# A change to a kernel

A Trainium2 kernel in Tile. Each change is traced through the code before it is run; then its result is given, and at the end why.

## The inputs

From the reference program:

~~~python
D_MODEL = 1024
BATCH = 1
SEQ = 256
DEPTH = 2
MEM_LEN = 256
EPS = 1e-6
D_FF = 2816
CONV_WIDTH = 3
CONV_CH = D_MODEL // 2
SWA_HEADS = 8
SWA_KV_HEADS = 2
SWA_HEAD_DIM = 64
WINDOW = 128
MOBA_HEADS = 8
MOBA_KV_HEADS = 4
MOBA_HEAD_DIM = D_MODEL // MOBA_HEADS
MOBA_BLOCK = 256
MOBA_TOPK = 3
MOBA_Q_CHUNK = 16
REL_BUCKETS = 32
REL_MAX_DIST = 128
REL_HEADS = SWA_HEADS
XA_HEADS = 4
XA_HEAD_DIM = 128
XA_W = XA_HEADS * XA_HEAD_DIM
N_EVEN = (DEPTH + 1) // 2
N_ODD = DEPTH // 2
SWA_Q_W = SWA_HEADS * SWA_HEAD_DIM
SWA_KV_W = SWA_KV_HEADS * SWA_HEAD_DIM
EVEN_IN = 3 * CONV_CH + SWA_Q_W + 2 * SWA_KV_W
EVEN_MIX = CONV_CH + SWA_Q_W
MOBA_Q_W = MOBA_HEADS * MOBA_HEAD_DIM
MOBA_KV_W = MOBA_KV_HEADS * MOBA_HEAD_DIM
ODD_IN = MOBA_Q_W + 2 * MOBA_KV_W
kernel_name = 'hybrid_shortconv_swa_moba_macaron'
_drawn_inputs = setup_inputs
def setup_inputs(seed: int = 0) -> dict:
    key = jax.random.key(seed)
    ks = jax.random.split(key, 32)
    f32 = jnp.float32
    def w(k, shape, fan_in):
        return jax.random.normal(k, shape, f32) * fan_in ** -0.5
    def gain(k, shape):
        return 1.0 + 0.02 * jax.random.normal(k, shape, f32)
    return {
        'x': jax.random.normal(ks[0], (BATCH, SEQ, D_MODEL), f32),
        'mem': jax.random.normal(ks[1], (BATCH, MEM_LEN, D_MODEL), f32),
        'ffn1_norm': gain(ks[2], (DEPTH, D_MODEL)),
        'ffn1_w_gate': w(ks[3], (DEPTH, D_MODEL, D_FF), D_MODEL),
        'ffn1_w_up': w(ks[4], (DEPTH, D_MODEL, D_FF), D_MODEL),
        'ffn1_w_down': w(ks[5], (DEPTH, D_FF, D_MODEL), D_FF),
        'mix_norm': gain(ks[6], (DEPTH, D_MODEL)),
        'ev_w_in': w(ks[7], (N_EVEN, D_MODEL, EVEN_IN), D_MODEL),
        'ev_conv_w': w(ks[8], (N_EVEN, CONV_WIDTH, CONV_CH), CONV_WIDTH),
        'ev_sinks': 0.5 * jax.random.normal(ks[9], (N_EVEN, SWA_HEADS), f32),
        'ev_w_out': w(ks[10], (N_EVEN, EVEN_MIX, D_MODEL), EVEN_MIX),
        'od_w_in': w(ks[11], (N_ODD, D_MODEL, ODD_IN), D_MODEL),
        'od_w_out': w(ks[12], (N_ODD, MOBA_Q_W, D_MODEL), MOBA_Q_W),
        'rel_bias': 0.2 * jax.random.normal(ks[13], (REL_BUCKETS, REL_HEADS), f32),
        'xa_norm': gain(ks[14], (DEPTH, D_MODEL)),
        'xa_w_q': w(ks[15], (DEPTH, D_MODEL, XA_W), D_MODEL),
        'xa_w_kv': w(ks[16], (DEPTH, D_MODEL, 2 * XA_W), D_MODEL),
        'xa_w_o': w(ks[17], (DEPTH, XA_W, D_MODEL), XA_W),
        'mem_norm': gain(ks[18], (D_MODEL,)),
        'ffn2_norm': gain(ks[19], (DEPTH, D_MODEL)),
        'ffn2_w_gate': w(ks[20], (DEPTH, D_MODEL, D_FF), D_MODEL),
        'ffn2_w_up': w(ks[21], (DEPTH, D_MODEL, D_FF), D_MODEL),
        'ffn2_w_down': w(ks[22], (DEPTH, D_FF, D_MODEL), D_FF),
        'final_norm': gain(ks[23], (D_MODEL,)),
    }
def setup_inputs(seed=0):
    import zlib
    import numpy as np
    out = dict(_drawn_inputs(seed))
    spreads = {}
    factors = {'ffn1_norm': 4.157,
     'ev_sinks': 5.402,
     'xa_norm': 8.0,
     'mem_norm': 8.0,
     'ffn2_norm': 6.158,
     'final_norm': 2.901}
    for name, (base, spread) in spreads.items():
        noise = np.random.default_rng([zlib.crc32(name.encode()), seed]).standard_normal(out[name].shape)
        drawn = base * np.exp(spread * noise) if base else spread * noise
        out[name] = __import__('jax').numpy.asarray(drawn.astype(out[name].dtype))
    for name, factor in factors.items():
        out[name] = (out[name] * factor).astype(out[name].dtype)
    return out
~~~

## The kernel

This version passes the check below. Parts that the changes do not touch are left out, as marked.

~~~python
import heapq
import math
from collections import deque
from contextlib import ExitStack
from itertools import chain
import numpy as np
import concourse.bacc as bacc
import concourse.bass as bass
import concourse.tile as tile
from concourse import mybir
from concourse.bass_utils import run_bass_kernel_spmd
from concourse.masks import make_identity
# ... lines 13 to 18 left out
DRAM = bass.MemoryType.DRAM
P = 128
D = 1024
KT = D // P
S = 256
FF = 2816
FT = FF // P
# ... lines 26 to 32 left out
BLK = 8
CHUNK = 16
SIDE = 4
FIRST = KT * SIDE
STEP = S + KT + SIDE * P
NTILES = 4 * (2 * KT * FT + FT * KT) + KT * 18 + KT * KT + KT * 16 + KT * KT + 2 * (KT * 12 + 4 * KT)
CHUNKS = (NTILES - FIRST) // CHUNK
SEVEN = 12
# ... lines 41 to 50 left out
class Stream:
    AHEAD_BLOCKS = 4
    AHEAD_CHUNKS = 3
    BUFS = 5
    def __init__(self, nc, pool, first, src):
        self.nc, self.pool, self.first, self.src = nc, pool, first, src
        self.taken = 0
        self.order, self.place = [], []
        self.sums = {}
        self.raw, self.split = {}, {}
# ... lines 61 to 65 left out
        self.part = None
        self.pin = None
    def _raw(self):
        return self.pool.tile([P, CHUNK * P], F32, name="raw", bufs=4)
    def load_first(self):
        rows = []
        for k in range(KT):
# ... lines 73 to 75 left out
            cuts = (0, S + KT + P, STEP) if k == 0 else (0, STEP)
# ... lines 77 to 97 left out
    def begin(self):
# ... lines 99 to 101 left out
        hi = self.pool.tile([P, BLK * P], F32R, name="whi", bufs=self.BUFS)
        lo = self.pool.tile([P, BLK * P], F32R, name="wlo", bufs=self.BUFS)
# ... lines 104 to 107 left out
        return hi, lo, self.sums[v]() if v in ADDED else self.raw[c], left, right
    def piece(self, block, i, j):
        hi, lo, raw, left, right = block
        o = left + i * P if i < BLK // 2 else right + (i - BLK // 2) * P
        src, at = raw[:, o:o + (j - i) * P], slice(i * P, j * P)
# ... lines 113 to 123 left out
    def fill(self):
# ... lines 125 to 129 left out
        cuts = (0, BLK // 2, BLK) if self.fine else (0, BLK)
# ... lines 131 to 135 left out
    def take(self, name, layer, row, col, n=1, rows=1, other=None):
        i = self.taken
        self.taken += n
        for k in range(n if name else 0):
            at = k % 2 * P
            tile = ((name, layer, row, col + k * P, 1) if n == 1 else
                    ((name, other)[k // 2], layer, row, col + at, 1) if other else
                    (name, layer, row, col + 2 * at + k // 2, 2) if rows == 1 else
                    (name, layer, row + at, col + k // 2, 2))
            if i + k < FIRST:
                self.order.append(tile)
            else:
                v, o = divmod(i + k - FIRST, CHUNK)
                self.place.append((self.ring(v), o, tile))
        b, o = divmod(i, BLK)
        assert o + n <= BLK and n in (1, 4)
        self._load_to(self.chunk_of(b)[0] + 1 + self.AHEAD_CHUNKS)
        self._due_to(b + 1 + self.AHEAD_BLOCKS)
        while self.n_split <= b:
            self.fill()
        if self.part and self.n_split == b + 1 and o + n > BLK // 2:
            self.step()
        hi, lo = self.split[b]
        return hi[:, o * P:(o + n) * P], lo[:, o * P:(o + n) * P]
class Order:
# ... lines 161 to 164 left out
    def after(self, delay, fn, cost):
        heapq.heappush(self.tasks, (self.t + delay, self.n, fn, cost))
        self.n += 1
    def run(self, fillers):
        fillers = deque(fillers)
        while self.tasks or fillers:
            if self.tasks and self.tasks[0][0] <= self.t:
                self._task()
                continue
            ready = fillers[0][0]() if fillers else math.inf
            if ready <= self.t or (fillers and not self.tasks):
                _, fn, cost = fillers.popleft()
                self.t = max(self.t, ready if ready < math.inf else self.t)
                self.t += cost
                fn()
            elif self.tasks and self.tasks[0][0] <= ready:
                self.t = self.tasks[0][0]
                self._task()
            else:
                self.t = ready
    def _task(self):
        _, _, fn, cost = heapq.heappop(self.tasks)
# ... lines 187 to 190 left out
def paired(t):
    return t.rearrange("p (b a) -> p a b", b=2)
# ... lines 193 to 196 left out
class Split:
    def __init__(self, t):
        v = t.rearrange("p (b m a) -> p b m a", b=2, m=2)
        self.v, self.hi, self.lo = v, v[:, :, 0], v[:, :, 1]
        self.both = paired(t)
        self.high, self.low = self.both[:, :P], self.both[:, P:]
def build(nc, tc, ctx, a):
    consts = ctx.enter_context(tc.tile_pool(name="consts", bufs=1))
    wpool = ctx.enter_context(tc.tile_pool(name="wpool", bufs=1))
    act = ctx.enter_context(tc.tile_pool(name="act", bufs=1))
    psum = ctx.enter_context(tc.tile_pool(name="psum", bufs=1, space=PSUM))
    dram = ctx.enter_context(tc.tile_pool(name="dram", bufs=1, space=DRAM))
    def acc_tile():
        return psum.tile([P, 512], F32, name="acc", bufs=4)
    def sc_tile():
        return psum.tile([P, 512], F32, name="sc", bufs=2)
    def tr_tile():
        return psum.tile([P, 512], F32, name="tr", bufs=2)
# ... lines 215 to 218 left out
    def p2():
        return act.tile([P, 512], F32R, name="p2", bufs=4)
# ... lines 221 to 224 left out
    ws = Stream(nc, wpool, a["w0"], a["w"])
# ... lines 226 to 237 left out
    for _ in range(WARM):
# ... lines 239 to 252 left out
        n.waiting = []
        n.keep = keep
        return n
    def normed_tile(n, k, src, stream=None, g=None, on_dve=False):
# ... lines 257 to 262 left out
        nc.vector.scalar_tensor_tensor(x2.lo, halves(src), g, x2.hi.bitcast(F32), op0=ALU.mult, op1=ALU.subtract)
# ... lines 264 to 282 left out
    def norm_scale(n, delay=2300, unpin=False, wide=True, turn=True):
        def sums():
            pt = tr_tile()
            ms = act.tile([P, 2], F32, name="ms", bufs=2)
            for t in range(2):
                part = n.acc[:, t * P:(t + 1) * P]
# ... lines 289 to 314 left out
    def when_scaled(n, fn):
        if n.ready:
            fn()
        else:
            n.waiting.append(fn)
    def mm(ps, w, x2, start, stop):
        nc.tensor.matmul(ps, w[0], x2.both, start=start, stop=False)
        nc.tensor.matmul(ps[:, :S], w[1], x2.high, start=False, stop=stop)
    def mm_narrow(ps, w, x2, start, stop):
        nc.tensor.matmul(ps[:, :S], w[0], x2.high, start=start, stop=False)
        nc.tensor.matmul(ps[:, :S], w[0], x2.low, start=False, stop=False)
        nc.tensor.matmul(ps[:, :S], w[1], x2.high, start=False, stop=stop)
    def join(out, ps):
        nc.scalar.activation(halves(out), unpaired(ps[:, S:]), AF.Copy)
        nc.vector.tensor_tensor(halves(out), unpaired(ps[:, :S]), halves(out), op=ALU.add)
        return out
    def copied(out, ps):
        nc.scalar.activation(halves(out), unpaired(ps[:, :S]), AF.Copy)
        return out
    def group(name, layer, c, n, evac, scaled=True):
        cell = []
        def part(ks):
            def go():
                if ks[0] == 0:
                    cell.append(acc_tile())
                ps = cell[0]
                for k in ks:
                    mm_narrow(ps, ws.take(name, layer, k * P, c), n.x[k], k == 0, k == KT - 1)
                if ks[-1] == KT - 1:
                    src = unpaired(ps[:, :S])
                    if not scaled:
                        evac(src)
                        return
                    if not n.ready:
                        src = halves(w1())
                        nc.scalar.activation(src, unpaired(ps[:, :S]), AF.Copy)
                    when_scaled(n, lambda: evac(src))
            return always, go, len(ks) * 327
        return [part(range(4)), part(range(4, 8))]
    def group_tok(name, layer, c, n, evac):
        ps = []
        def part(ks):
            def go():
                if ks[0] == 0:
                    ps.extend(acc_tile() for _ in range(2))
                for k in ks:
                    wh, wl = (paired(w) for w in ws.take(name, layer, k * P, c, 4))
# ... lines 362 to 369 left out
        return [part(range(k, k + 2)) for k in range(0, KT, 2)]
    def add_to_x(j, part, nxt):
        nc.vector.tensor_tensor(halves(x[:, j]), part, halves(x[:, j]), op=ALU.add)
        normed_tile(nxt, j, x[:, j], x)
    def split_into(x2, src):
        nc.scalar.activation(x2.hi, src, AF.Copy)
        nc.vector.tensor_tensor(x2.lo, src, x2.hi.bitcast(F32), op=ALU.subtract)
        return x2
    def h_tile():
        return Split(act.tile([P, 2 * S], F32R, name="h", bufs=FT))
    def split_tile(src):
        return split_into(h_tile(), src)
    def split_all(parts):
        for hi, _, src in parts:
            nc.scalar.activation(hi, src, AF.Copy)
        for hi, lo, src in parts:
            nc.vector.tensor_tensor(lo, src, hi.bitcast(F32), op=ALU.subtract)
    def to_tokens(tok, k):
        t = act.tile([P, 2 * S], F32, name="q2", bufs=2)
        tc.keep_in_program_order(nc.vector.transpose(t.rearrange("q (a g j) -> q g a j", a=4, g=4),
                                                     x[:, k:k + 2].rearrange("p k (u a i) -> p (k u) a i", u=2, a=4)))
        tc.keep_in_program_order(nc.sync.dma_start(tok[k // 2], t))
    def placed(at):
        return [at + o // 2 + i for i, o in enumerate(PLACES)]
    def quarters(which, layer):
        at, here = placed(AT[which, layer]), RING + 2 * list(AT).index((which, layer))
        return [a["w"][c] for c in (here, here + 1, ws.ring(at[2]), ws.ring(at[4]))]
    bases = {}
    def load_bases(which, layer, pin):
        w11, w12, w21, w22 = quarters(which, layer)
        bases[which, layer] = tiles = [act.tile([P, CHUNK * P], F32, name=name, bufs=1) for name in ("k2", "bias")]
        for t, w in zip(tiles, (w11, w12)):
            ins = nc.gpsimd.dma_start(t, w)
            if pin:
                tc.keep_in_program_order(ins)
        tc.keep_in_program_order(nc.gpsimd.dma_start(tiles[1], w22, accum_op=ALU.add))
    def ffn(which, layer, n, nxt, first=False, last=False):
# ... lines 407 to 409 left out
        def turned_back(f0, s, c):
            t = act.tile([P, 8 * c * 32], F32, name=(("v", "kT", "v", "k2", "kT", "v") if sevens else ("v", "k2") * 3)[f0 // 4], bufs=1)
            to = t.rearrange("p (b u c i) -> p u c b i", b=4, u=2, c=c)
            for u in range(2):
                nc.vector.transpose(to[:, u], s[u].rearrange("p (c b j) -> p c b j", c=c, b=4))
            d = dram.tile([P, 8 * c * 32], F32, name="turn", bufs=2)
# ... lines 416 to 419 left out
            back = t.rearrange("p (a u c i) -> p c u a i", a=4, u=2, c=c)
            def split():
                for i in range(c):
                    h[f0 + i] = x2 = h_tile()
                    hi, lo = (m.rearrange("p u (a i) -> p u a i", a=4) for m in (x2.hi, x2.lo))
                    tc.keep_in_program_order(nc.scalar.activation(hi, back[:, i], AF.Copy))
                    tc.keep_in_program_order(nc.vector.tensor_tensor(lo, back[:, i], hi.bitcast(F32), op=ALU.subtract))
            pe.after({0: 34000, 4: 34000, 8: 28000, SEVEN: 30000}.get(f0, 26000) if sevens else
                     28000 if f0 < FT // 4 * 4 - 4 else 22000, split, 0)
        def rows_of(name, c, bank, evac, other=None):
            ps = []
            def part(ks):
                def go():
                    if ks[0] == 0:
                        ps.extend(bank() for _ in range(2))
                    for k in ks:
                        wh, wl = (paired(w) for w in ws.take(name, layer, k * P, c, 4, other=other))
# ... lines 437 to 445 left out
            return [part(range(k, k + 2)) for k in range(0, KT, 2)]
        def hidden(f0):
            state = {}
            def r(u):
                return n.rcol[:, u:u + 1]
            def gated(ps):
                state["s"] = [w2() for _ in range(2)]
                for u in range(2):
                    nc.scalar.activation(state["s"][u], ps[u], AF.Silu, scale=r(u))
            def product(ps):
                for u, t in enumerate(state["s"]):
                    nc.vector.scalar_tensor_tensor(t, ps[u], r(u), t, op0=ALU.mult, op1=ALU.mult)
                turned_back(f0, state["s"], 4)
            def both(ps):
                ts = [w2()[:, :S] for _ in range(2)]
                for u, t in enumerate(ts):
# ... lines 462 to 469 left out
        def seven(f0, at):
            w11, w12, w21, w22 = quarters(which, layer)
            at = placed(at)
            for i, name in enumerate((gate, up)):
                for p in range(4):
                    for k in range(4):
                        ws.place.append((RING + 2 * list(AT).index((which, layer)) + i, 4 * p + k,
# ... lines 477 to 479 left out
            def add(t, w):
                tc.keep_in_program_order(nc.gpsimd.dma_start(t, w, accum_op=ALU.add))
                done.append(id(t))
# ... lines 483 to 490 left out
            def scaled(k):
                if k % 2 == 0:
                    sides["x", k // 2] = act.tile([P, 2, S], F32, name="p2", bufs=4)
                tc.keep_in_program_order(nc.scalar.activation(sides["x", k // 2][:, k % 2], x[:, k], AF.Copy,
                                                              scale=col(n.key, k)))
            def side(i):
                sides["t", i] = t = w2()
                for j in range(2):
                    at = slice(2 * j, 2 * j + 2)
                    k0, k1, q0, q1 = (sides["x", j + 2 * q][:, :, u * P:(u + 1) * P] for q in range(2) for u in range(2))
                    ahead = sides["t", 2 * (i - 2)].rearrange("p (k s) -> p k s", k=4)[:, at] if i > 1 else None
                    x0, x1, op = ((k0, k1, ALU.subtract), (q1, k1, ALU.subtract),
                                  (q1, ahead, ALU.add), (q0, ahead, ALU.subtract))[i]
                    out = t.rearrange("p (k s) -> p k s", k=4)[:, at]
                    tc.keep_in_program_order(nc.vector.tensor_tensor(out, x0, x1, op=op))
                hi, lo = (act.tile([P, 512], F32R, name="h", bufs=FT) for _ in range(2))
                nc.scalar.activation(hi, t, AF.Copy)
                nc.vector.tensor_tensor(lo, t, hi.bitcast(F32), op=ALU.subtract)
                for p in range(4):
                    sides[p, i] = [m[:, p * P:(p + 1) * P] for m in (hi, lo)]
            for k in range(KT):
                pe.after(4000+1000*k, lambda k=k: scaled(k), 0)
            for i, d in enumerate((13000,17500,22000,26500)):
                pe.after(d, lambda i=i: side(i), 0)
# ... lines 515 to 520 left out
            def product(left, evac, name=None, row=0):
                def go():
                    ps = tr_tile()
                    for p in range(4):
                        wh, wl = (paired(w) for w in ws.take(name, layer, row + p * P, f0 * P, 4))
# ... lines 526 to 532 left out
            def part(q, u):
# ... lines 534 to 537 left out
            def q1(ps):
                nc.scalar.activation(keep("q1"), ps, AF.Copy)
                add(one, w12)
            def q7(ps):
                nc.scalar.activation(keep("q7"), ps, AF.Copy)
                add(two, w11)
                pe.after(18000, lambda: add(two, w21), 0)
            def q5(ps):
                nc.scalar.activation(keep("q5"), ps, AF.Copy)
                add(one, w22)
            def q3(ps):
                nc.scalar.activation(keep("q3"), ps, AF.Copy)
# ... lines 550 to 553 left out
            def q6(ps):
                u2, u3, t = kept["q1"], kept["q7"], kept["q5"]
                tt(u2, u2, ps, op=ALU.subtract)
                tt(u3, u3, u2, op=ALU.add)
                tt(u2, u2, t, op=ALU.add)
                stt(t, t, -1.0, u3, op0=ALU.mult, op1=ALU.subtract)
                tt(u2, kept["q3"], u2, op=ALU.subtract)
# ... lines 561 to 567 left out
            return [product(part(0, 0), q1), product(mixed(0), q7), product(part(1, 0), q2, gate, 4 * P),
                    product(mixed(1), q5), product(mixed(3), q3, up, 4 * P), product(mixed(2), q6),
                    product(part(1, 1), q4)]
        def have(ks):
            return lambda: math.inf if any(h[k] is None for k in ks) else 0.0
        def down(j, ks, cell):
            def go():
                if ks[0] == 0:
                    cell.append((sc_tile if j in (4, 5) else acc_tile)())
                ps = cell[0]
                ws.fine = j == KT - 1
                for k in ks:
                    w = ws.take(f"{which}_w_down", layer, k * P, j * P)
                    (mm_narrow if ws.fine else mm)(ps, w, h[k], k == 0, k == FT - 1)
                if ks[-1] == FT - 1:
                    for part in (ps[:, :S],) if ws.fine else (ps[:, :S], ps[:, S:]):
                        nc.vector.scalar_tensor_tensor(halves(x[:, j]), unpaired(part), 0.5, halves(x[:, j]),
                                                       op0=ALU.mult, op1=ALU.add)
                    normed_tile(nxt, j, x[:, j], x)
                ws.flush()
            return have(ks), go, len(ks) * 327
        def downs():
            cells = [[] for _ in range(KT)]
            cuts = (0, SEVEN, FT // 4 * 4, FT) if sevens else (0, FT // 4 * 4 - 4, FT // 4 * 4, FT)
            return ([down(j, range(*cut), cells[j]) for cut in zip(cuts, cuts[1:]) for j in range(4)] +
                    [down(j, range(FT), cells[j]) for j in range(4, KT)])
        def down_tok():
            late = 2 * (ws.BUFS - 1)
            pss, got, mean = {}, {}, [EPS, EPS]
            def part(fs, *regions):
                c = regions[0][1] // 512
                def go():
                    for f in fs:
                        if (f, c) not in got:
                            got[f, c] = ws.take(f"{which}_w_down", layer, f * P, c * 512, 4)
                        for reg in regions:
# ... lines 604 to 607 left out
                            wh, wl = (paired(w)[:, (c0 - c * 512) // 2:(c1 - c * 512) // 2] for w in got[f, c])
# ... lines 609 to 612 left out
                    if fs[-1] == FT - 1:
                        for u, c0, c1 in regions:
                            pe.after(0 if c else 15000, lambda u=u, at=slice(c0, c1), ps=pss[u, c0, c1]: evac_tok(u, at, ps), 0)
                return have(fs), go, sum(len(fs) * (c1 - c0) * 654 // 512 for _, c0, c1 in regions)
            def evac_tok(u, at, ps):
                xtok = back["y"]
# ... lines 619 to 632 left out
                cuts = (0, 384, 704, D)
                nc.scalar.activation(xtok[:, u, :cuts[1]], xtok[:, u, :cuts[1]], AF.Copy, scale=r)
                nc.scalar.dma_start(out[:, :cuts[1]], xtok[:, u, :cuts[1]])
                for i, j in zip(cuts[1:], cuts[2:]):
                    nc.vector.tensor_scalar(xtok[:, u, i:j], xtok[:, u, i:j], r, None, op0=ALU.mult)
                    nc.sync.dma_start(out[:, i:j], xtok[:, u, i:j])
            end = range(FT - late, FT)
            right = ((0, 512, D), (1, 512, 768), (1, 768, D))
            return [part(range(i, i + 2), (0, 0, 512), (1, 0, 512)) for i in range(0, FT, 2)] + [
                part(range(FT - late), *right)] + [part(end, reg) for reg in right]
        if first:
            for k in range(KT):
                pe.after(12000 + 1800 * (k // 2), lambda k=k: squares(n, k, x), 0)
        norm_scale(n, 18900 if first else 7500 if sevens else 2300, unpin=True, turn=not first, wide=False)
        if last:
            gfin = []
            tok, back = dram.tile([KT // 2, P, 2 * S], F32, name="tok"), {}
            def from_tokens():
                t = act.tile([P, 2 * D], F32, name="bias", bufs=1)
                for b in range(4):
                    tc.keep_in_program_order(nc.gpsimd.dma_start(
# ... lines 654 to 656 left out
                def natural(k):
                    y = back["y"] = back.get("y") or act.tile([P, 2, D], F32, name="k2", bufs=1)
                    for u in range(2):
                        tc.keep_in_program_order(nc.scalar.activation(
                            y[:, u, k * P:(k + 1) * P].rearrange("q (p j) -> q p j", p=4), v[:, u, k // 2, k % 2], AF.Copy))
                for k in range(KT):
                    pe.after(28000+700*k, lambda k=k: natural(k), 0)
            def last_factors():
                gfin.extend(act.tile([P, 512], F32, name="p2", bufs=4) for _ in range(2))
                src = a["final_norm"]
                for i, g in enumerate(gfin):
                    tc.keep_in_program_order(nc.sync.dma_start(
                        g, bass.AP(tensor=src.tensor, offset=src.offset + i * 512, ap=[[0, P], [1, 512]])))
            pe.after(125000, last_factors, 0)
            for k in range(0, KT, 2):
                pe.after(16000 + 9000 * (k // 2), lambda k=k: to_tokens(tok, k), 0)
            pe.after(114500, from_tokens, 0)
        at = AT.get((which, layer))
        groups = [f0 for f0 in range(0, FT, 4) if at is None or f0 != SEVEN]
        ups = [f for f0 in groups for f in hidden(f0)]
        if at is not None:
            if which == "ffn2":
                load_bases(which, layer, False)
            if not layer:
                pe.after(118000, lambda: load_bases("ffn1", 1, True), 0)
            assert ws.taken == FIRST + at * CHUNK, (ws.taken, at)
            for i, f in enumerate(seven(SEVEN, at)):
                ups.insert(PLACES[i] + i, f)
        pe.run(ups + (down_tok() if last else downs()))
    def small(name):
        return act.tile([P, 2], F32, name=name, bufs=4)
    def normalize(pr, spans, den):
        inv = small("inv")
        nc.vector.reciprocal(inv, den)
        for t, (a0, a1) in enumerate(spans):
            nc.scalar.activation(pr[:, a0:a1], pr[:, a0:a1], AF.Copy, scale=inv[:, t:t + 1])
    CAUSAL = ((0, P), (P, 3 * P))
    FULL = ((0, S), (S, 2 * S))
    def softmax(pss, bias, sink):
        pr = w2()
        neg, den = small("neg"), small("den")
        for t, (a0, a1) in enumerate(CAUSAL):
            view = halves if len(pss[t].shape) == 3 else lambda v: v
            b = bias[:, :] if t else bias[:, P:]
            nc.vector.tensor_tensor_reduce(view(pr[:, a0:a1]), pss[t], view(b), -1.0,
                                           -NEG if sink is None else sink[1], ALU.add, ALU.min, neg[:, t:t + 1])
        for t, (a0, a1) in enumerate(CAUSAL):
            nc.scalar.activation(pr[:, a0:a1], pr[:, a0:a1], AF.Exp, bias=neg[:, t:t + 1], scale=-1.0,
# ... lines 705 to 712 left out
        normalize(pr, CAUSAL, den)
        return pr
    def q2_tile():
        return Split(act.tile([P, 2 * S], F32R, name="q2", bufs=2))
    def attend_all(n, q2, k2, v2, values, done):
        state = {}
        def go_scores():
            ps = state["ps"] = sc_tile()
            for t in range(2):
                out = ps[:, t * S:(t + 1) * S]
                qh, ql = (q2.v[:, t, m] for m in range(2))
                nc.tensor.matmul(out, qh, k2.high, start=True, stop=False)
                nc.tensor.matmul(out, qh, k2.low, start=False, stop=False)
                nc.tensor.matmul(out, ql, k2.high, start=False, stop=True)
            when_scaled(n, soft)
        def soft():
            ps, pr = state["ps"], w2()
# ... lines 730 to 732 left out
            for t, (a0, a1) in enumerate(FULL):
                nc.scalar.activation(halves(pr[:, a0:a1]), unpaired(ps[:, a0:a1]), AF.Exp, bias=neg[:, t:t + 1],
# ... lines 735 to 737 left out
            for t, (a0, a1) in enumerate(FULL):
                r = inv[:, t:t + 1]
                nc.vector.reciprocal(r, den[:, t:t + 1])
                if t == 0:
                    nc.vector.tensor_scalar(pr[:, a0:a1], pr[:, a0:a1], r, None, op0=ALU.mult)
                else:
                    nc.scalar.activation(pr[:, a0:a1], pr[:, a0:a1], AF.Copy, scale=r)
            ws.step()
            state["p"] = pr
            pe.after(4300, go_turn, 450)
        def go_turn():
            if len(turned) > 1:
                pe.after(500, go_turn, 0)
                return
            turned.append(True)
            pt, pr = tr_tile(), state["p"]
            for t in range(2):
                for u in range(2):
                    at = (2 * t + u) * P
                    nc.tensor.transpose(pt[:, at:at + P], pr[:, t * S + u * P:t * S + (u + 1) * P], ident)
            hi, lo = p2(), p2()
            nc.scalar.activation(hi, pt, AF.Copy)
            nc.vector.tensor_tensor(lo, pt, hi.bitcast(F32), op=ALU.subtract)
            ws.step()
            state["pT"] = [m.rearrange("p (b u a) -> p u a b", b=2, u=2) for m in (hi, lo)]
            pe.after(2200, go_weigh, 680)
        def go_weigh():
            if values() > pe.t:
                pe.after(min(values() - pe.t, 1300), go_weigh, 0)
                return
            turned.pop()
            out = tr_tile()[:, :S]
            hi, lo = state["pT"]
            for u in range(2):
                vh, vl = v2(u)
                nc.tensor.matmul(out, vh, hi[:, u], start=u == 0, stop=False)
                nc.tensor.matmul(out, vh, lo[:, u], start=False, stop=False)
                nc.tensor.matmul(out, vl, hi[:, u], start=False, stop=u == 1)
            done(split_tile(unpaired(out)))
# ... lines 777 to 783 stand in the diff
                pe.after(400, go_turn, 0)
                return
            turned.append(True)
            first, last = tr_tile(), tr_tile()
            for s, pr in enumerate(prs):
                for to, at in ((0, 0), (1, 1)):
                    nc.tensor.transpose(first[:, s * S + to * P:s * S + (to + 1) * P], pr[:, at * P:(at + 1) * P], ident)
            for s, pr in enumerate(prs):
                nc.tensor.transpose(last[:, s * P:(s + 1) * P], pr[:, 2 * P:3 * P], ident)
            hi, lo, end = p2(), p2(), p2()
            nc.scalar.activation(hi, first, AF.Copy)
            nc.vector.tensor_tensor(lo, first, hi.bitcast(F32), op=ALU.subtract)
            end = Split(end)
            nc.scalar.activation(end.hi, halves(last[:, :S]), AF.Copy)
            nc.vector.tensor_tensor(end.lo, halves(last[:, :S]), end.hi.bitcast(F32), op=ALU.subtract)
            state["pT"] = (paired(hi), paired(lo)), (end.high, end.low)
            pe.after(1600, go_weigh, 1000)
        def go_weigh():
            turned.clear()
            out = tr_tile()
            for t, (ph, pl) in enumerate(state["pT"]):
                ps = out if t == 0 else out[:, S:]
                vh, vl = v2(t)
                nc.tensor.matmul(ps, vh, ph, start=t == 0, stop=False)
                nc.tensor.matmul(ps, vh, pl, start=False, stop=False)
# ... lines 809 to 815 stand in the diff
            ps = sc_tile()
            for t, (out, kh, kl) in enumerate(((ps[:, :P], k2.hi[:, 0], k2.lo[:, 0]), (ps[:, P:3 * P], k2.high, k2.low))):
                qh, ql = (q2.v[:, t, m] for m in range(2))
                nc.tensor.matmul(out, qh, kh, start=True, stop=False)
                nc.tensor.matmul(out, qh, kl, start=False, stop=False)
                nc.tensor.matmul(out, ql, kh, start=False, stop=True)
            prs.append(softmax([ps[:, :P], unpaired(ps[:, P:3 * P])], bias, None))
        pe.after(1400, go_scores, 680)
    def attend_two(q, k2, v2, biases, sinks, done):
        state = {}
        def go_scores():
            q2 = split_into(q2_tile(), halves(q))
            both = [sc_tile(), sc_tile()]
            for t in range(2):
                ps = both[t][:, :(t + 1) * S]
                kh, kl = (paired(k)[:, :(t + 1) * P] for k in k2)
                qh, ql = (q2.v[:, t, m] for m in range(2))
                nc.tensor.matmul(ps, qh, kh, start=True, stop=False)
                nc.tensor.matmul(ps, qh, kl, start=False, stop=False)
# ... lines 835 to 862 stand in the diff
        return fillers
    line = dram.tile([2, 8, 384], F32, name="line")
    dists = dram.tile([2, P, 8, 384], F32, name="dists")
    def make_bias(behind):
        t = act.tile([8, 768 + BUCKETS + 1], F32, name="kT", bufs=1)
        by, tab = t[:, :768], t[:, 768:]
        nc.gpsimd.tensor_copy(tab[:, :1], behind[:8, :1])
        nc.gpsimd.dma_start(tab, a["table"])
        w, near = 384, S - BUCKETS // 2
        for col, i, j in runs():
# ... lines 873 to 882 left out
    def load_bias(which):
        t = act.tile([P, 8, 256], F32, name="bias", bufs=1)
        src = bass.AP(tensor=dists.tensor, offset=dists.offset + which * P * 8 * 384 + 127,
                      ap=[[8 * 384 - 1, P], [384, 8], [1, 256]])
        tc.keep_in_program_order(nc.gpsimd.dma_start(t, src))
        return t
    made = {}
    def k_groups(name, layer, c, n, k2):
# ... lines 891 to 896 left out
        return [f for h in range(4) for f in group(name, layer, c + h * P, n, evac(h))]
    def v_group(name, layer, c, n, vh, vl):
        def evac(pss):
            for t, ps in enumerate(pss):
                r = n.rcol[:, t:t + 1]
                nc.scalar.activation(vh[:, t], ps, AF.Copy, scale=r)
                nc.vector.scalar_tensor_tensor(vl[:, t], ps, r, vh[:, t].bitcast(F32), op0=ALU.mult, op1=ALU.subtract)
        return group_tok(name, layer, c, n, evac)
    def mem_v_group(layer, half, vh, vl):
        at = slice(half * S, (half + 1) * S)
        ps = []
        def evac(t):
            r = mn.rcol[:, t:t + 1]
            nc.scalar.activation(vh[:, t, at], ps[t], AF.Copy, scale=r)
            nc.vector.scalar_tensor_tensor(vl[:, t, at], ps[t], r, vh[:, t, at].bitcast(F32), op0=ALU.mult, op1=ALU.subtract)
        def part(k0):
            def go():
                if k0 == 0:
                    ps.extend(acc_tile()[:, :S] for _ in range(2))
                w = [[paired(w) for w in ws.take("xa_w_kv", layer, k * P, 512 + half * S, 4, 2)] for k in (k0, k0 + 2)]
# ... lines 917 to 928 left out
        return [part(0), part(4)]
# ... lines 930 to 933 left out
    def kv2_tiles():
        k = act.tile([P, 4 * S], F32R, name="kT", bufs=1)
        for s in range(4):
            r = slice(64 * (1 - s % 2), 64 * (1 - s % 2) + 64)
# ... lines 938 to 940 left out
    def even_mixer(n, nxt, bias, sinks, kv2, extra):
        k2, v2 = kv2
        o = [None] * 8
        def evac_k(t):
            kT = w1()
            nc.vector.tensor_tensor(halves(kT), t, halves(n.rbc), op=ALU.mult)
            for s in range(2):
                r, at = slice(64 * s, 64 * s + 64), slice(s * S, (s + 1) * S)
                nc.scalar.activation(k2[0][r, at], kT[r], AF.Copy)
                nc.vector.tensor_tensor(k2[1][r, at], kT[r], k2[0][r, at].bitcast(F32), op=ALU.subtract)
        def evac_v(t):
            vT = w1()
            nc.vector.tensor_tensor(halves(vT), t, halves(n.rbc), op=ALU.mult)
            def go():
# ... lines 955 to 957 left out
                nc.scalar.activation(v2[0], pt[:, :S], AF.Copy)
                nc.vector.tensor_tensor(v2[1], pt[:, :S], v2[0].bitcast(F32), op=ALU.subtract)
            pe.after(800, go, 150)
        def evac_q(i):
            def fn(t):
                q = w1()
                nc.vector.scalar_tensor_tensor(halves(q), t, 64 ** -0.5, halves(n.rbc), op0=ALU.mult, op1=ALU.mult)
                attend_two(q, k2, lambda t: [v[:, t * P:(t + 1) * P] for v in v2], [bias[:, i], bias[:, i + 4]],
                           [[t[:, h:h + 1] for t in sinks] for h in (i, i + 4)], collector(o, 4 + i))
            return fn
        conv = {}
        def evac_c(c):
            def fn(t):
                conv[c] = act.tile([P, S], F32, name="cg", bufs=1)
                nc.scalar.activation(halves(conv[c]), t, AF.Copy)
            return fn
# ... lines 974 to 976 left out
        def evac_u(c):
            def fn(t):
                u = w1()
                nc.vector.tensor_tensor(halves(u), t, halves(n.rsq), op=ALU.mult)
                cv = act.tile([P, S + 2], F32, name="cv", bufs=2)
                nc.gpsimd.memset(cv[:, :2], 0.0)
                nc.gpsimd.tensor_tensor(cv[:, 2:], u, conv[c], op=ALU.mult)
                conv[c] = cv
            return fn
        def evac_b(c):
            def fn(t):
                cv = conv[c]
                taps = [col("conv", j * 4 + c) for j in range(3)]
                b = w1()
                nc.vector.tensor_tensor(halves(b), t, halves(n.rbc), op=ALU.mult)
                y = w1()
                nc.scalar.activation(y, cv[:, :S], AF.Copy, scale=taps[0])
                nc.vector.scalar_tensor_tensor(y, cv[:, 1:S + 1], taps[1], y, op0=ALU.mult, op1=ALU.add)
                nc.vector.scalar_tensor_tensor(y, cv[:, 2:S + 2], taps[2], y, op0=ALU.mult, op1=ALU.add)
                nc.vector.tensor_tensor(y, y, b, op=ALU.mult)
                collector(o, c)(split_tile(halves(y)))
                ws.flush()
# ... lines 999 to 1009 stand in the diff
    def odd_mixer(n, nxt, bias, extra):
        k2 = [h_tile() for _ in range(4)]
        vh, vl = (act.tile([P, 2, 512], F32R, name=name, bufs=1) for name in ("kT", "v"))
        o = [None] * 8
        prs = [[] for _ in range(4)]
        def evac_q(h):
            c, s = divmod(h, 2)
            def store(out):
                tiles = [h_tile() for _ in range(2)]
                split_all([(t.hi, t.lo, halves(out[:, i])) for i, t in enumerate(tiles)])
                for i, t in enumerate(tiles):
                    collector(o, 2 * c + i)(t)
            def fn(t):
                q = w1()
# ... lines 1024 to 1037 stand in the diff
        def scale():
            n.rs = small("rs")
            nc.vector.tensor_scalar(n.rs, n.rcol, 128 ** -0.5, None, op0=ALU.mult)
        def evac_q(h):
            def fn(t):
                at = slice(h * P, (h + 1) * P)
                attend_all(n, split_into(q2_tile(), t), k2[h], lambda u: (v2[:, 0, u, at], v2[:, 1, u, at]),
                           lambda: made.get((layer, h // 2), math.inf), collector(o, h))
                ws.step()
            return fn
        when_scaled(n, scale)
        norm_scale(n, wide=False, turn=False)
        ws.pin = tc.keep_in_program_order
        f = [group("xa_w_q", layer, h * P, n, evac_q(h), scaled=False) for h in range(4)]
        v = [mem_v_group(layer, i, v2[:, 0], v2[:, 1]) for i in range(2)]
        pe.run(f[0] + f[1] + v[0] + f[2] + f[3] + v[1] + out_proj("xa_w_o", layer, o, nxt, (2, 3)))
# ... lines 1054 to 1056 left out
    for k in range(KT):
# ... lines 1058 to 1060 left out
        cuts = (0, 1, SIDE) if k == 0 else (0, SIDE)
        for i, j in zip(cuts, cuts[1:]):
# ... lines 1063 to 1067 left out
    nxt = xn(("mix_norm", 0))
    early = {}
# ... lines 1070 to 1075 left out
        mem = wpool.tile([P, KT, S], F32, name="raw", bufs=4)
# ... lines 1077 to 1083 left out
    pe.after(30000, biases, 0)
    pe.after(60000, mem_scale, 0)
    pe.after(100000, lambda: early.update(bias=load_bias(0)), 0)
    ffn("ffn1", 0, n, nxt, first=True)
    bias, sinks = early["bias"], (vecs[:, VCOL["sinks"]:VCOL["sinks"] + 8], nsinks)
    def mem_keys(layer):
        k2 = act.tile([P, 4, 2 * S], F32R, name="k2", bufs=1)
        keys[layer] = [Split(k2[:, h]) for h in range(4)]
        pe.after(9000, lambda: [normed_tile(mn, k, m[:, k]) for m in [load_mem()] for k in range(KT)], 0)
        return k_groups("xa_w_kv", layer, 0, mn, keys[layer])
    keys = {}
    n, nxt = nxt, xn(("xa_norm", 0))
    even_mixer(n, nxt, bias, sinks, kv2_tiles(), mem_keys(0))
    n, nxt = nxt, xn(("ffn2_norm", 0))
    memory(0, n, nxt, keys[0])
    n, nxt = nxt, xn(("ffn1_norm", 1))
    ffn("ffn2", 0, n, nxt)
    n, nxt = nxt, xn(("mix_norm", 1))
    pe.after(114000, lambda: early.update(bias=load_bias(1)), 0)
    ffn("ffn1", 1, n, nxt)
    n, nxt = nxt, xn(("xa_norm", 1))
    odd_mixer(n, nxt, early["bias"], mem_keys(1))
    n, nxt = nxt, xn(("ffn2_norm", 1))
    memory(1, n, nxt, keys[1])
    ffn("ffn2", 1, nxt, None, last=True)
    assert len(ws.order) + len(ws.place) == NTILES, (len(ws.order), len(ws.place), NTILES)
    return ws.order, ws.place
def runs():
    n = 255 - np.arange(S)
    exact = BUCKETS // 2
    nf = np.maximum(n, 1).astype(np.float32)
    large = exact + (np.log(nf / np.float32(exact)) / np.float32(math.log(MAX_DIST / exact))
                     * np.float32(BUCKETS - exact)).astype(np.int32)
    bucket = np.where(n < exact, n, np.minimum(large, BUCKETS - 1))
    cuts = [0] + [i for i in range(1, S) if bucket[i] != bucket[i - 1]] + [S]
    return [(BUCKETS - 1 - int(bucket[i]), i, j) for i, j in zip(cuts, cuts[1:])]
def tokens_last(m):
# ... lines 1121 to 1127 stand in the diff
    a["out"] = nc.dram_tensor("out", (S, D), F32, kind="ExternalOutput").ap()
    with tile.TileContext(nc, schedule_with_timeline_sim=True) as tc, ExitStack() as ctx:
        order, place = build(nc, tc, ctx, a)
    heads = np.concatenate([np.r_[i * 64:i * 64 + 64, (i + 4) * 64:(i + 4) * 64 + 64] for i in range(4)])
    cols = np.r_[0:1536, 1536 + heads, 2048:2304]
    rows = np.r_[0:512, 512 + heads]
    w = {k: inp[k] for k in inp if "_w_" in k}
    w["ev_w_in"] = inp["ev_w_in"][:, :, cols]
    w["ev_w_out"] = inp["ev_w_out"][:, rows]
    xT = tokens_last(inp["x"][0])
# ... lines 1138 to 1143 left out
    for i, t in enumerate(order):
# ... lines 1145 to 1165 left out
~~~

## The check

Each version is built for the chip and then run in the instruction-level simulator with its race detector on. The run must end, and the outputs must be finite and agree with the reference within bounds. A version can fail by a data race, a semaphore race, a deadlock, NaN or inf, wrong values, a read of memory that it has not written, or a refusal by the build. The simulator fills memory that was never written with NaN and refuses most reads of bytes that still belong to an earlier tile. Tile gives a tile its slot at its first write; tiles of one tag take their slots in the order in which the code first writes them, while other ready work may be reordered; a deadlock over slots is found when the kernel is built.

## Change 1, to the kernel above

~~~diff
--- before.py
+++ after.py
@@ -777,7 +777,7 @@
             ws.step()
         pe.after(1000, go_scores, 680)
     turned = []
-    def weigh_two(prs, v2, store, delay):
+    def weigh_two(prs, v2, store, delay, by_dma):
         state = {}
         def go_turn():
             if turned:
@@ -809,7 +809,37 @@
                 nc.tensor.matmul(ps, vl, ph, start=False, stop=t == 1)
             store(out.rearrange("p (q s) -> p s q", s=2))
             ws.flush()
-        pe.after(delay, go_turn, 700)
+        def go_blocks():
+            state["t"] = t = act.tile([P, 6 * P], F32, name="pT", bufs=2)
+            to = t.rearrange("p (b n i) -> p n b i", b=4, n=6)
+            for s, pr in enumerate(prs):
+                for out, at in ((to[:, 2 * s:2 * s + 2], slice(0, 2 * P)), (to[:, 4 + s:5 + s], slice(2 * P, 3 * P))):
+                    tc.keep_in_program_order(nc.vector.transpose(out, pr[:, at].rearrange("p (n b j) -> p n b j", b=4, j=32)))
+            d = dram.tile([P, 6 * P], F32, name="pturn", bufs=2)
+            nc.gpsimd.dma_start(d, t)
+            for b in range(4):
+                nc.gpsimd.dma_start(t[32 * b:32 * b + 32].rearrange("j (a x) -> j a x", a=4),
+                                   d.rearrange("(a j) (b x) -> b j a x", a=4, b=4)[b])
+            pe.after(by_dma, go_split, 0)
+        def go_split():
+            back = state["t"].rearrange("p (a n i) -> p n a i", a=4, n=6)
+            hi, lo, end = p2(), p2(), Split(p2())
+            pairs = [(hi.rearrange("p (n a i) -> p n a i", n=4, a=4), lo.rearrange("p (n a i) -> p n a i", n=4, a=4), back[:, :4]),
+                     (*(m.rearrange("p s (a i) -> p s a i", a=4) for m in (end.hi, end.lo)), back[:, 4:])]
+            for h, _, src in pairs:
+                tc.keep_in_program_order(nc.scalar.activation(h, src, AF.Copy))
+            for h, l, src in pairs:
+                tc.keep_in_program_order(nc.vector.tensor_tensor(l, src, h.bitcast(F32), op=ALU.subtract))
+            state["pT"] = (paired(hi), paired(lo)), (end.high, end.low)
+            pe.after(1500, go_weigh_done, 1000)
+        def go_weigh_done():
+            held = list(turned)
+            go_weigh()
+            turned.extend(held)
+        if by_dma:
+            pe.after(delay + 200, go_blocks, 0)
+        else:
+            pe.after(delay, go_turn, 700)
     def attend_causal(q, k2, bias, prs):
         def go_scores():
             q2 = split_into(q2_tile(), halves(q))
@@ -835,28 +865,29 @@
                 nc.tensor.matmul(ps, ql, kh, start=False, stop=True)
             state["p"] = [softmax([ps[:, :(t + 1) * S].rearrange("p (k s) -> p s k", s=2)[:, s] for t, ps in enumerate(both)],
                                   biases[s], sinks[s]) for s in range(2)]
-            weigh_two(state["p"], v2, store, 5600)
+            weigh_two(state["p"], v2, store, 5600, 14000)
         def store(out):
             x2 = h_tile()
             parts = [(slice(64 * s, 64 * s + 64), out[64 * s:64 * s + 64, s]) for s in range(2)]
             split_all([(x2.hi[r], x2.lo[r], halves(src)) for r, src in parts])
             done(x2)
         pe.after(1400, go_scores, 1000)
-    def out_proj(name, layer, o, nxt, early):
+    def out_proj(name, layer, o, nxt, early, order=None):
         n_k = len(o)
+        order = order or range(n_k)
         fillers = []
         for js, cuts in ((range(0, 4), (0, *early, n_k)), (range(4, 8), (0, n_k))):
             ps = {}
-            for part, j in [(range(*cut), j) for cut in zip(cuts, cuts[1:]) for j in js]:
+            for part, j in [(order[slice(*cut)], j) for cut in zip(cuts, cuts[1:]) for j in js]:
                 def ready(part=part):
                     got = [o[k] for k in part]
                     return math.inf if any(g is None for g in got) else max(g[1] for g in got)
                 def go(j=j, part=part, ps=ps):
-                    if part[0] == 0:
+                    if part[0] == order[0]:
                         ps[j] = acc_tile()
                     for k in part:
-                        mm_narrow(ps[j], ws.take(name, layer, k * P, j * P), o[k][0], k == 0, k == n_k - 1)
-                    if part[-1] == n_k - 1:
+                        mm_narrow(ps[j], ws.take(name, layer, k * P, j * P), o[k][0], k == order[0], k == order[-1])
+                    if part[-1] == order[-1]:
                         add_to_x(j, unpaired(ps[j][:, :S]), nxt)
                         ws.flush()
                 fillers.append((ready, go, len(part) * 327))
@@ -999,11 +1030,13 @@
             return fn
         W = "ev_w_in"
         f = group(W, 0, 2048, n, evac_k) + group(W, 0, 2176, n, evac_v)
-        for i in range(4):
-            f += group(W, 0, 1536 + i * P, n, evac_q(i))
+        q = [group(W, 0, 1536 + i * P, n, evac_q(i)) for i in range(4)]
+        g = []
         for c in range(4):
-            f += group(W, 0, 512 + c * P, n, evac_c(c), scaled=False) + group(W, 0, 1024 + c * P, n, evac_u(c))
-            f += group(W, 0, c * P, n, evac_b(c))
+            g += [group(W, 0, 512 + c * P, n, evac_c(c), scaled=False), group(W, 0, 1024 + c * P, n, evac_u(c)),
+                  group(W, 0, c * P, n, evac_b(c))]
+        for t in (q[0], *g[:2], q[1], *g[2:5], q[2], *g[5:8], q[3], *g[8:]):
+            f += t
         when_scaled(n, square_scale)
         norm_scale(n)
         pe.run(f + extra + out_proj("ev_w_out", 0, o, nxt, ()))
@@ -1024,14 +1057,14 @@
                 nc.vector.scalar_tensor_tensor(halves(q), t, 128 ** -0.5, halves(n.rbc), op0=ALU.mult, op1=ALU.mult)
                 attend_causal(q, k2[c], bias[:, h], prs[c])
                 if s == 1:
-                    weigh_two(prs[c], lambda t: [v[:, t, c * P:(c + 1) * P] for v in (vh, vl)], store, 6600)
+                    weigh_two(prs[c], lambda t: [v[:, t, c * P:(c + 1) * P] for v in (vh, vl)], store, 6600, (11000, 12500, 0, 0)[c])
             return fn
         W = "od_w_in"
         f = k_groups(W, 0, 1024, n, k2) + v_group(W, 0, 1536, n, vh, vl)
         for h in range(8):
             f += group(W, 0, h * P, n, evac_q(h))
         norm_scale(n)
-        pe.run(f + extra + out_proj("od_w_out", 0, o, nxt, (6,)))
+        pe.run(f + extra + out_proj("od_w_out", 0, o, nxt, (2, 4, 6)))
     def memory(layer, n, nxt, k2):
         o = [None] * 4
         v2 = act.tile([P, 2, 2, 512], F32R, name="bias", bufs=1)
@@ -1121,7 +1154,7 @@
     return np.ascontiguousarray(m.reshape(S, KT, P).transpose(2, 1, 0))
 def kernel(**inputs):
     inp = {k: np.asarray(v) for k, v in inputs.items()}
-    nc = bacc.Bacc("TRN2", target_bir_lowering=False, num_devices=1)
+    nc = bacc.Bacc("TRN2", target_bir_lowering=False, num_devices=1, dynamic_dma_scratch_size=8192)
     shapes = {"w0": (KT, P, STEP), "w": (CHUNKS, P, CHUNK * P), "xT": (P, KT, S), "memT": (P, KT, S), "vecs": (P, NVEC), "final_norm": (1, D),
               "table": (8, BUCKETS + 1)}
     a = {k: nc.dram_tensor(f"in_{k}", s, F32, kind="ExternalInput").ap() for k, s in shapes.items()}
~~~

### Trace

1. Hunks in order.
- `weigh_two` gains `by_dma`. New functions are `go_blocks` (tag "pT", bufs=2, and DRAM tag "pturn"), `go_split` (three "p2" tiles) and `go_weigh_done` (one "tr" tile through `go_weigh`).
- `attend_two` passes 14000.
- `out_proj` gains `order`.
- The even mixer interleaves its q groups with its conv groups.
- The odd mixer passes `(11000, 12500, 0, 0)[c]`, and its `out_proj` gets cuts (2, 4, 6).
- `dynamic_dma_scratch_size=8192`.

2. Does the block route give the right transpose? The vector transpose writes t[32a+i, b, n, j] = pr[32a+j, 128n+32b+i]. The return DMA writes t[32b+i, a, x] from d[32a+i, b, x], with x = (n, j). So t[32b+i, a, n, j] holds query 32a+j at key 32b+i. `back` reads it as "p n a i", which is key by (n, query). Blocks n=0..3 are s=0 blocks 0 and 1, then s=1 blocks 0 and 1, the same layout as `first[:, s * S + to * P]`. n=4,5 match `last`. The values are right.

3. Are the operands legal? `go_blocks` and `go_split` compute on SBUF tiles only. The transposes work on 32-wide blocks. The DMAs split partitions only on the DRAM side, and `t[32 * b:32 * b + 32]` keeps the partition in dim 0. The write to d, the reads of d and the rewrite of t all go through tiles, so Tile orders them.

4. Space: "pT" takes 2 × 768 × 4 = 6144 bytes per partition. The Trainium skill's SBUF page puts the descriptor scratch at 16 KiB per partition, so a scratch of 8192 gives back 8192. Net space does not shrink. The new Pool DMAs carry 128 rows out and 4 × 128 runs back, far below a ring of 8 KiB per partition.

5. `out_proj`: `order` is never passed, so it is `range(n_k)`. Slices of a range are ranges, `part[0] == order[0]` is k = 0, and `order[-1]` is n_k-1. With (2, 4, 6) the four "acc" tiles stay open over parts 0-1, 2-3, 4-5 and 6-7. These fillers come after all groups, so no other "acc" user cuts in. `ws.take` records the changed order itself.

6. Even mixer order: q0, c0, u0, q1, b0, c1, u1, q2, b1, c2, u2, q3, b2, c3, u3, b3. "cg" (bufs=1) is read in `evac_u(c)` before `evac_c(c+1)`. "cv" has two slots and at most two live tiles. The total number of takes is unchanged. The q groups lie at least 7848 apart, so a split and its weigh (1500 later) finish before the next split, and no `go_turn` runs there. The even mixer closes.

7. Odd mixer: can `go_turn` of a PE pair fall between `go_split` and `go_weigh_done` of a DMA pair? The guard is `if turned:`, but `go_split` never appends to `turned`, so nothing excludes it. It depends on the `Order` clock, which can be run by hand. A group is two fillers of 4 × 327 = 1308, scores cost 680, a turn 700. Time 0 is the end of group h=0, and scores0 is due at 1400.
- h1a 1308, h1b 2616: scores1 due 4016, blocks0 due 2616 + 6800 = 9416.
- scores0 to 3296, h2a 4604, scores1 to 5284, h2b 6592: scores2 due 7992.
- h3a 7900, h3b 9208: scores3 due 10608, blocks1 due 16008.
- scores2 to 9888. blocks0 runs at 9888, so split0 is due 20888.
- h4a 11196, scores3 to 11876, h4b 13184: scores4 due 14584.
- h5a 14492, h5b 15800: scores5 due 17200, and turn of c=2 due 15800 + 6600 = 22400.
- scores4 to 16480. blocks1 runs there: split1 due 28980.
- h6a 17788, scores5 to 18468, h6b 19776: scores6 due 21176.
- h7a 21084: split0 (20888) runs, weigh0 due 22584.
- h7b 22392: scores7 due 23792, turn of c=3 due 28992.
- scores6 runs to 23072. The heap now holds turn2 at 22400 and weigh0 at 22584, both due. The smaller is taken: turn2 first, then weigh0.

8. Does that order fit the slots? Code order is split0, turn2, weigh0.
- "p2", bufs=4: split0 writes hi0, end0, lo0; turn2 writes hi2 into the fourth slot. lo2 needs one of split0's tiles released. Their last readers are weigh0's matmuls.
- "tr", bufs=2: turn2's `first, last = tr_tile(), tr_tile()` are written by the transposes and take both slots. weigh0's `out = tr_tile()` is written later in code, so it needs `first` or `last` released.
- `first` is released only after `nc.vector.tensor_tensor(lo, first, ...)`, which writes lo2. `last` is released after `end.hi` and `end.lo`, whose tile comes after lo2 in "p2".
So lo2 waits for weigh0's matmuls, weigh0's first matmul waits for a "tr" slot, and both "tr" slots wait for lo2 or end2. That closes a cycle.

9. Can reordering break it? Tiles of one tag are first written in code order, so weigh0's `out` cannot overtake `first` and `last`, nor can end2 overtake lo2. Moving ready work does not help. In the old code `turned.append(True)` preceded every claim of these tiles and held until the weigh, so this interleaving could not arise.

10. How firm is the clock? Lines 187 to 190 of `_task` are left out. Whether the cost is added before or after `fn` changes none of the due times above up to turn2: the scores schedule nothing and blocks0 and split0 cost 0. The gap between 22400 and 22584 is small, but both are derived from printed delays. A pending task with cost inherited from the norm phase would move it; k groups alone take 10464 before h=0, so none is visible. The second pair repeats the shape: split1 due 28980, turn3 due 28992, weigh1 at least 1500 after split1.

11. Weighing: transposed values, DMA ordering, space, `out_proj` and the even mixer all close. The open fault is the unguarded mix of the DMA split with `go_turn`, where three held "p2" tiles of four and two "tr" slots form a cycle. It is met while the kernel is built, ahead of any numeric check. The forecast is a slot deadlock in the odd mixer, the remaining doubt being the unseen lines of the clock.

Verdict before the run: it deadlocks (chance of passing: 23 in 100).

### Result

The version deadlocked.

~~~text
DeadlockException: Deadlock detected!
Tile tr_7540 (needed by I-7541, InstMatmult from kernel.py::807) is waiting for a slot of tag 'tr' (without tag= or offset=, a tile's tag is its name) of pool 'psum' (bufs=2); all of that tag's slots are held by tr_7525, tr_7526.
Tile p2_7534 (needed by I-7537, InstTensorTensor from kernel.py::795) is waiting for a slot of tag 'p2' (without tag= or offset=, a tile's tag is its name) of pool 'act' (bufs=4); all of that tag's slots are held by p2_7479, p2_7480, p2_7481, p2_7533.
Tile k2_8684 (needed by I-8686, InstDMACopy from kernel.py::402) is waiting for a slot of tag 'k2' (without tag= or offset=, a tile's tag is its name) of pool 'act' (bufs=1); all of that tag's slots are held by k2_6845.
Tile whi_7877 (needed by I-7879, InstActivation from kernel.py::113) is waiting for a slot of tag 'whi' (without tag= or offset=, a tile's tag is its name) of pool 'wpool' (bufs=5); all of that tag's slots are held by whi_7678, whi_7682, whi_7831, whi_7859, whi_7873.
Tile raw_7998 (needed by I-7999, InstDMACopy from kernel.py::92) is waiting for a slot of tag 'raw' (without tag= or offset=, a tile's tag is its name) of pool 'wpool' (bufs=4); all of that tag's slots are held by raw_7716, raw_7776, raw_7829, raw_7925.
If the tiles on a line above must be live at the same time, raise bufs= for their tag or give some of them another tag.
  line 1162, in kernel: with tile.TileContext(nc, schedule_with_timeline_sim=True) as tc, ExitStack() as ctx:
~~~

## Trying a fix

Steps 7 to 9 found this fault. "tr_7540" is weigh0's out, held off by turn2's "tr_7525, tr_7526"; "p2_7534" is turn2's lo, held off by split0's "p2_7479, p2_7480, p2_7481" and its own hi "p2_7533". `go_split` must claim `turned` until its weigh, which `go_weigh_done` prevents.

~~~diff
--- before.py
+++ after.py
@@ -823,4 +823,8 @@
             pe.after(by_dma, go_split, 0)
         def go_split():
+            if turned:
+                pe.after(400, go_split, 0)
+                return
+            turned.append(True)
             back = state["t"].rearrange("p (a n i) -> p n a i", a=4, n=6)
             hi, lo, end = p2(), p2(), Split(p2())
@@ -832,9 +836,5 @@
                 tc.keep_in_program_order(nc.vector.tensor_tensor(l, src, h.bitcast(F32), op=ALU.subtract))
             state["pT"] = (paired(hi), paired(lo)), (end.high, end.low)
-            pe.after(1500, go_weigh_done, 1000)
-        def go_weigh_done():
-            held = list(turned)
-            go_weigh()
-            turned.extend(held)
+            pe.after(1500, go_weigh, 1000)
         if by_dma:
             pe.after(delay + 200, go_blocks, 0)
~~~

Turn2 now finds `turned` set, retries after weigh0, and the same holds for turn3 beside split1. A split also waits for an open turn, so no three "p2" tiles are claimed over another pair's. `go_weigh` clears the list, hence every retry ends. Even splits stay at least 7848 apart, within the two "pT" slots. Later weighs shift slot orders of "h" and "w2", and the smaller DMA scratch and left-out lines remain the doubt; a pass is likelier than not. Chance of passing: 77 in 100.

The patched version passed the check.

The patched version passes, so the guard cures the fault for the check, and the smaller scratch, the "pT" tiles and the cuts `(2, 4, 6)` pass with it; it was not run on a chip. It keeps every part of the change except `go_weigh_done`, which it drops, and gives up the overlap of a DMA pair's split-to-weigh with another pair's. The retry and the claim were run only together, so the need for each alone is not proven. For the check no other printed place had to be mended.

## Why change 1 failed

The rule that decides the case stands with the check: a slot is given at the first write, and tiles of one tag are first written in code order. The weigh that would free the "p2" slots therefore cannot take its "tr" tile ahead of the turn written before it. The original kernel was protected because `weigh_two` had only the guarded `go_turn`.

On a chip. The build stops while the instructions are being ordered, so no program exists and nothing reaches a chip.

The trace in hindsight. The forecast was right and reached the real cause. Steps 7 and 8 decided it, by the clock and by the slot count, and both hold. Step 10 rested on left-out lines of `_task`; the result settles that a turn did fall between a split and its weigh. The message does not name the pair, so the first and third are likely rather than proven. The second collision, 28980 against 28992, was not reported by the failing build, and the patched version guards it too. Steps 2 to 6 are in keeping with its pass.

To carry over. When a second path claims tiles from tags that an existing flag guards, check that it both tests and sets the flag, or that the slots suffice for both paths at once. Then run the issue clock for a claim by the old path between the new path's claim and its release, counting slots in each shared tag.
